# A change to a kernel

A Trainium2 kernel in raw Bass. Each change is traced through the code before it is run; then its result is given, and at the end why.

## The inputs

From the reference program:

~~~python
D_MODEL = 1024
BATCH = 1
SEQ = 256
DEPTH = 2
ATTN_HEADS = 8
ATTN_HEAD_DIM = 64
ATTN_WIDTH = ATTN_HEADS * ATTN_HEAD_DIM
IDX_HEADS = 4
IDX_HEAD_DIM = 64
MAX_TOPK = 256
Q_BLOCK = 128
HGRN_HEADS = 4
HGRN_KEY_DIM = 128
HGRN_VAL_DIM = 128
HGRN_F_WIDTH = HGRN_HEADS * HGRN_KEY_DIM
HGRN_WIDTH = HGRN_HEADS * HGRN_VAL_DIM
HGRN_CHUNK = 64
D_FF = -(-8 * D_MODEL // (3 * 256)) * 256
ROPE_THETA = 10000.0
EPS = 1e-6
IN_WIDTHS = (ATTN_WIDTH, ATTN_WIDTH, ATTN_WIDTH,
             IDX_HEADS * IDX_HEAD_DIM, IDX_HEAD_DIM, IDX_HEADS,
             HGRN_F_WIDTH, HGRN_F_WIDTH, HGRN_WIDTH, HGRN_WIDTH,
             D_MODEL, D_MODEL)
D_IN = sum(IN_WIDTHS)
DEPTH_2 = 1
D_MIX = D_MODEL
ATTN_WIDTH_2 = D_MIX // 2
HEAD_DIM = 64
N_HEADS = ATTN_WIDTH_2 // HEAD_DIM
CONV_WIDTH = D_MIX - ATTN_WIDTH_2
CONV_GROUPS = CONV_WIDTH // HEAD_DIM
CONV_K = 31
D_IN_2 = 3 * ATTN_WIDTH_2 + N_HEADS + 2 * CONV_WIDTH
D_FF_2 = int(math.ceil((8 * D_MODEL / 3) / 256) * 256)
def setup_inputs(seed=0):
    out = dict(first_inputs(seed))
    for name, value in second_inputs(seed + 1).items():
        if name != "x":
            out[name + "_2"] = value
    return out
def setup_inputs(seed=0):
    import zlib
    import numpy as np
    out = dict(_drawn_inputs(seed))
    spreads = {}
    factors = {'norm_mix': 4.07,
     'norm_ffn': 4.4,
     'q_norm': 8.0,
     'k_norm': 8.0,
     'hgrn_norm': 8.0,
     'hgrn_lower_bound': 6.234,
     'conv_b_2': 64.0,
     'conv_ln_g_2': 37.312,
     'conv_ln_b_2': 200.0,
     'mix_pre_g_2': 13.019,
     'mix_post_g_2': 34.224,
     'ffn_pre_g_2': 27.312,
     'ffn_post_g_2': 36.6,
     'ada_b_2': 4.0}
    for name, (base, spread) in spreads.items():
        noise = np.random.default_rng([zlib.crc32(name.encode()), seed]).standard_normal(out[name].shape)
        drawn = base * np.exp(spread * noise) if base else spread * noise
        out[name] = __import__('jax').numpy.asarray(drawn.astype(out[name].dtype))
    for name, factor in factors.items():
        out[name] = (out[name] * factor).astype(out[name].dtype)
    return out
~~~

## The kernel

This version passes the check below. Parts that the changes do not touch are left out, as marked.

~~~python
import math
from contextlib import ExitStack
import numpy as np
import concourse.bass as bass
from concourse import mybir
F32 = mybir.dt.float32
F32R = mybir.dt.float32r
I32 = mybir.dt.int32
U8 = mybir.dt.uint8
ALU = mybir.AluOpType
ACT = mybir.ActivationFunctionType
AX = mybir.AxisListType.X
P = 128
D = 1024
T = 256
NT = T // P
KC = D // P
DH = 64
H = 8
IH = 4
TOPK = 64
RH = 4
CH = 64
FF = 2816
FS = FF // 256
CONV_K = 31
SCALE = DH ** -0.5
EPS = 1e-6
NEG = -1e30
TAKEN = -3e38
LEVELS = (1, 2, 4, 8, 16, 32, 64)
LEVEL_UNITS = (1, 1, 0, 1, 0, 1, 0, 0)
RAW = 6
SPL = 3
UC = 256
COLS = {}
for _name, _n in (("norm_mix", 16), ("norm_ffn", 16), ("hgrn_norm", 2), ("lb", 8), ("mix_pre", 8), ("mix_post", 8),
                  ("ffn_pre", 8), ("ffn_post", 8), ("ada_b", 48), ("conv_b", 4), ("ln_g", 4), ("ln_b", 4),
                  ("c", 8), ("conv_w", 4 * CONV_K), ("b_f", 1)):
    COLS[_name] = (sum(n for _, n in COLS.values()), _n)
NPAR = sum(n for _, n in COLS.values())
CCOLS = {"ident": (0, 128), "vis": (128, 256), "inv": (384, 32), "eps": (416, 1)}
NCON = 417
W_AQ, W_AK, W_AV, W_IQ, W_IK, W_HQ, W_HF, W_HI, W_HG, W_GA, W_GB = (
    0, 512, 1024, 1536, 1792, 1860, 2372, 2884, 3396, 3908, 4932)
IKW = DH + IH
V_Q, V_K, V_V, V_F, V_VAL, V_GATE = 0, 512, 1024, 1536, 1544, 2056
PADW = T + CONV_K - 1
def ffn_units(b):
    out = []
    for i in range(FS):
        out += [("gate", b, i, UC * i, UC), ("up", b, i, FF + UC * i, UC)]
        if i:
            out.append(("down", b, i - 1, 0, 0))
    out.append(("down", b, FS - 1, 0, 0))
    return out
# ... lines 57 to 77 left out
UNITS = plan_units()
U0 = {b: min(n for n, u in enumerate(UNITS) if u[1] == b) for b in range(3)}
UOUT = {b: min(n for n, u in enumerate(UNITS) if u[:2] == ("out", b)) for b in range(3)}
UFF = {b: min(n for n, u in enumerate(UNITS) if u[:2] == ("gate", b)) for b in range(3)}
ADA_LAYER = 12
ADA_STEP = (1, 2, 3, 4, 5, 5, 6, 7, 8, 9, 9, 10)
ADA_AFTER = {UFF[b] + n: ADA_LAYER * b + j for b in range(2)
             for j, n in enumerate((3, 6, 11, 14, 17, 20, 23, 24, 26, 29, 32, 35))}
def dmas_of(m):
    return 2 if UNITS[m][0] == "merge" else 1
LANDED = []
for _m in range(len(UNITS)):
    LANDED.append((LANDED[_m - RAW] if _m >= RAW else 0) + 16 * dmas_of(_m))
def scaled_after(u):
    return u[1] < 2 and (u[2] in ("ix0", "ix1", "aq0", "aq1", "ak0", "ak1") or u[0] in ("gate", "up") and u[2] < 2)
def shifted(u):
    return u[1] == 2 and (u[2] in ("gate0", "val0") or u[0] in ("gate", "up") and u[2] == 0)
def first_half(u):
    return u[0] == "tw" and u[2][-1] == "0"
def evac_engine(u):
    kind, b, name = u[:3]
    if kind == "up":
        return "gu"
    if kind == "merge" or (kind == "out" and b < 2) or (kind == "gate" and scaled_after(u)) or name in ("val0", "val1", "f") or shifted(u):
        return "dve"
    return None if kind == "down" or first_half(u) else "act"
def plan_banks():
    count, bank, last, out = {"act": 0, "dve": 0, "gu": 0}, 0, {}, []
# ... lines 106 to 124 left out
BANKS = plan_banks()
def build(nc, a, out):
    base = (nc.sbuf_base + 31) // 32 * 32
    def at(name, shape, dt, off_kb):
        return nc.alloc_sbuf_tensor_at(name, shape, dt, offset=base + int(off_kb * 1024))[:]
# ... lines 130 to 169 left out
    AT = at("AT", [P, RH, 3, P], F32, 167)
# ... lines 171 to 190 left out
    cv = at("conv_acc", [P, 4, T], F32, 188)
    diag = [at(f"conv_diagonal{j}", [P, P], F32, (194, 155, 148, 124)[j // 8] + 0.5 * (j % 8)) for j in range(CONV_K)]
    yc_h = at("conv_out_hi", [P, 4, T], F32R, 148)
    yc_l = at("conv_out_lo", [P, 4, T], F32R, 155)
# ... lines 195 to 200 left out
    def small(name, shape, dt=F32):
        t = nc.alloc_sbuf_tensor_at(name, shape, dt, offset=top[0])[:]
        top[0] += (int(np.prod(shape[1:])) * (1 if dt == U8 else 4) + 31) // 32 * 32
        return t
# ... lines 205 to 230 left out
    def pc(name, i=0, n=1):
        o = COLS[name][0] + i
        return par[:, o:o + n]
    S = [nc.alloc_psum_tensor(f"stream{i}", [P, 512], F32)[:] for i in range(4)]
    A = [nc.alloc_psum_tensor(f"steps{i}", [P, 512], F32)[:] for i in range(4)]
    sem = nc.alloc_semaphore
    class Event:
        def __init__(self, name, n=1):
            self.sem, self.n, self.seen = sem(name), n, 0
        def at(self, b, i=0):
            return self.sem, b * self.n + i + 1
        def upto(self, b):
            return self.sem, (b + 1) * self.n
    class Lane:
        def __init__(self, name):
            self.sem, self.count, self.last = sem(name), 0, None
        def step(self):
            self.count += 1
            self.last = (self.sem, self.count)
            return self.sem, 1
        def mark(self, event):
            event.seen += 1
            self.last = (event.sem, event.seen)
            return event.sem, 1
# ... lines 255 to 257 left out
    def lo_at(m):
        return split_lo, m + 1
# ... lines 260 to 296 left out
    evac["gu"] = f_gu.sem
    c_diag, c_tap, c_pe = Event("diagonals_set", 4), Event("last_chunk_summed"), Event("last_chunk_set")
    c_rows, v_set = Event("cum_rows_set"), Event("values_set")
    c_f, c_cum, c_conv, c_ms, c_mu, c_cen, c_sq, c_var, c_rs, c_aff, c_act, c_hi, c_lo = (
        Event(n, k) for n, k in (
            ("f_parts", 1), ("cum_set", 1), ("conv_set", 1), ("conv_sum", 1), ("conv_mean", 1),
            ("conv_centred", 1), ("conv_squares", 1), ("conv_var", 1), ("conv_rstd", 1), ("conv_affine", 4),
            ("conv_silu", 4), ("conv_hi_set", 4), ("conv_lo_set", 4)))
    def name_of(m):
        return UNITS[m][2]
    def unit(b, name):
        return next(m for m, u in enumerate(UNITS) if u[1] == b and u[2] == name and u[0] in ("tm", "tw", "fm"))
    def ncols(m):
        return {"down": UC, "merge": UC}.get(UNITS[m][0], UNITS[m][4])
    def held(m):
        return 2048 if UNITS[m][0] in ("down", "merge") else (4 if UNITS[m][0] == "tw" else KC) * ncols(m)
    def bank(m, i=0):
        return S[BANKS[m][0][i]]
    def evacuated(m):
        return evac[evac_engine(UNITS[m])], BANKS[m][2]
    HEAD_ORDER = (0, 2, 1, 3, 4, 6, 5, 7)
    conv_bank = bank(UOUT[2] + 3)
    def logit_bank(B, h):
        c = (h // 2) % 2
        return B[h % 2 + 2 * (h // 4)][:, T * c:T * c + T]
    def pair_bank(i, g):
        return A[2 * ((i + 1) % 2) + g].rearrange("p (c t q) -> p c t q", c=2, t=NT)
    def pair_free(b, i, g):
        if i < 0:
            return r_diag.at(b, g)
        return r_free.at(b, 2 * i + g) if i < 5 else r_copy.at(b, 2 * (i - 5) + g)
    def heads(ap, n):
        return ap.rearrange("p t (h d) -> p t h d", h=n)
    def block_cols(w, b, c, n):
        return w[b].rearrange("(k p) n -> p k n", p=P)[:, :, c:c + n]
    def load_ada(sp, i):
        b, j = i // ADA_LAYER, i % ADA_LAYER
        if j == 0:
            sp.wait_ge(unit_done, UOUT[b])
            sp.wait_ge(*g_lo.at(b, 3))
        if i >= 2:
            sp.wait_ge(ada_summed, i - 1)
        sp.dma_start(ada_raw[i % 2].rearrange("p (k n) -> p k n", n=UC), block_cols(a["ada_w_2"], 0, UC * i, UC))\
            .then_inc(ada_landed[i % 2], 16)
# ... lines 341 to 380 left out
    def _(pe):
        cur = [0]
        def three(dst, w_h, w_l, x_h, x_l, start, stop):
            pe.matmul(dst, w_h, x_h, start=start, stop=False, skip_group_check=True)
            pe.matmul(dst, w_h, x_l, start=False, stop=False, skip_group_check=True)
            return pe.matmul(dst, w_l, x_h, start=False, stop=stop, skip_group_check=True)
        def merge_half(m, half):
            hi = wh[m % SPL].rearrange("p (k n) -> p k n", k=KC)
            lo = wl[m % SPL].rearrange("p (k n) -> p k n", k=KC)
            x_h, x_l = (yh_h, yh_l) if half else (ya_h, ya_l)
            for n in range(2):
                for k in range(4):
                    ws = (slice(None), 4 * half + k, slice(P * n, P * n + P))
                    mm = three(bank(m, half)[:, T * n:T * n + T], hi[ws], lo[ws], x_h[:, k, :], x_l[:, k, :], k == 0, k == 3)
            return mm
        def first_merges(b):
            m = cur[0]
            cur[0] += 2
            pe.wait_ge(*a_lo.upto(b))
            for i in range(2):
                pe.wait_ge(*lo_at(m + i))
                for e, c in BANKS[m + i][1]:
                    pe.wait_ge(evac[e], c)
                merge_half(m + i, 0)
            pe.wait_ge(*r_lo.at(b))
            for i in range(2):
                merge_half(m + i, 1).then_inc(unit_done, 1)
        def stream(count, before=None, between=None):
# ... lines 409 to 427 left out
                def in_order(n_out, n_in):
                    order = [(n, k) for n in range(n_out) for k in range(n_in)]
                    return sorted(order, key=lambda x: x[1] // 2) if by_pair else order
                def ready(k):
                    for x in wait.pop(k, ()):
                        pe.wait_ge(*x)
# ... lines 434 to 480 left out
        def modulation(b):
            if b == 0:
                for e, c in BANKS[ada_unit][1]:
                    pe.wait_ge(evac[e], c)
            pe.wait_ge(ada_summed, ADA_LAYER * (b + 1))
            for j in range(2 * ADA_LAYER):
                mm = pe.matmul(ada_bank[b][:, j:j + 1], ada_sum[:, j // 2, P * (j % 2):P * (j % 2) + P], ones[:, 0:1],
                               start=True, stop=True)
            mm.then_inc(ada_done, 1)
        def norm_sum(ni):
            for j in range(4):
                pe.wait_ge(*n_fold.at(ni, j))
                mm = pe.matmul(A[0][:, 0:T], ones, hn[:, 2 * j, :], start=j == 0, stop=j == 3)
            mm.then_inc(n_ms.sem, 1)
        def square_sum(ni, j):
            pe.wait_ge(*n_sq.at(ni, j))
            for k in (2 * j, 2 * j + 1):
                mm = pe.matmul(A[0][:, 0:T], ones, hn[:, k, :], start=k == 0, stop=k == KC - 1)
            if j == 3:
                mm.then_inc(n_ms.sem, 1)
        def post_sum(i):
            if i:
                pe.wait_ge(*y_copied.at(0, 0))
            for j in range(4):
                pe.wait_ge(*p_fold.at(i, j))
                mm = pe.matmul(A[0][:, 0:T], ones, hn[:, 2 * j, :], start=j == 0, stop=j == 3)
            mm.then_inc(p_ms.sem, 1)
        def normed(ni, pairs=range(4)):
            return {2 * j: [n_lo.at(ni, j)] for j in pairs}
        def gained(ni, pairs=range(4)):
            return {2 * j: [x_lo.at(ni, j)] for j in pairs}
        def transposes(dst_banks, src, ev, chunks):
            for c in range(chunks):
                for t in range(NT):
                    mm = pe.transpose(dst_banks[c // 2][:, T * (c % 2) + P * t:T * (c % 2) + P * t + P],
                                      src[:, t, P * c:P * c + P], ident)
                if c % 2 == 1 or chunks == 1:
                    mm.then_inc(ev.sem, 1)
        def attend(b, qt, free):
            n_s = P * (qt + 1)
            qs = slice(P * qt, P * qt + P)
            B = A
            for x in free:
                pe.wait_ge(*x)
            for n, h in enumerate(HEAD_ORDER):
                if (b, qt, n) == (2, 1, 4):
                    yield
                    pe.wait_ge(*a_lo.at(2, 0))
                o = DH * (h % 2)
                dst = logit_bank(B, h)[:, 0:n_s]
                if b == 2:
                    mm = pe.matmul(dst, qa[0:DH + H, h, qs], ka[0:DH + H, h, 0:n_s], start=True, stop=True)
                else:
                    mm = pe.matmul(dst, qT[o:o + DH, h // 2, qs], kT[o:o + DH, h // 2, 0:n_s], start=True, stop=True)
                if n % 2:
                    mm.then_inc(a_lg.sem, 1)
            yield
            pe.wait_ge(*a_ex.at(b, qt))
            n_t = 0
            for h in range(H):
                for s in range(qt + 1):
                    mm = pe.transpose(B[n_t // 4][:, P * (n_t % 4):P * (n_t % 4) + P], pr[:, h, P * s:P * s + P], ident)
                    n_t += 1
                    if n_t % 4 == 0:
                        mm.then_inc(a_pt.sem, 1)
            yield
            pv = B[2] if qt == 0 else B[0]
            for h in range(H):
                if h % (4 // (qt + 1)) == 0:
                    pe.wait_ge(*a_pte.at(b, (0, 2)[qt] + h // (4 // (qt + 1))))
                for s in range(qt + 1):
                    mm = pe.matmul(pv[:, DH * h:DH * h + DH], prT[:, h, s, :], v[:, s, DH * h:DH * h + DH],
                                   start=s == 0, stop=s == qt)
            mm.then_inc(a_pv.sem, 1)
            yield
            pe.wait_ge(*a_y.at(b, qt))
            dst = B[3] if qt == 0 else B[1]
            for c in range(4):
                mm = pe.transpose(dst[:, P * c:P * c + P], ytm[:, qt, P * c:P * c + P], ident)
            mm.then_inc(a_yt.sem, 1)
            yield
        def last_chunk():
            for e, c in BANKS[UOUT[2] + 3][1]:
                pe.wait_ge(evac[e], c)
            pe.wait_ge(*evacuated(unit(2, "val1")))
            for j in range(CONV_K):
                if j % 8 == 0:
                    if j:
                        yield
                    pe.wait_ge(*c_diag.at(0, j // 8))
                mm = pe.matmul(conv_bank[:, 0:T], diag[j], upad[:, 3, j:j + T], start=j == 0, stop=j == CONV_K - 1)
            mm.then_inc(c_tap.sem, 1)
            yield
        def out_block(m, k, n, x_h, x_l, kk):
            ws = (slice(None), k, slice(P * n, P * n + P))
            hi = wh[m % SPL].rearrange("p (k n) -> p k n", k=KC)
            lo = wl[m % SPL].rearrange("p (k n) -> p k n", k=KC)
            return three(bank(m)[:, T * n:T * n + T], hi[ws], lo[ws], x_h[:, kk, :], x_l[:, kk, :], k == 0 and n == 0,
                         k == KC - 1)
        def first_outs():
            m = cur[0]
            cur[0] += SPL
            pe.wait_ge(*a_lo.upto(2))
            for i in range(SPL):
                pe.wait_ge(*lo_at(m + i))
                for e, c in BANKS[m + i][1]:
                    pe.wait_ge(evac[e], c)
                for n in range(2):
                    for k in range(4):
                        out_block(m + i, k, n, ya_h, ya_l, k)
            for i in range(SPL):
                for k in range(4):
                    if i == 0:
                        pe.wait_ge(*c_lo.at(0, k))
                    for n in range(2):
                        mm = out_block(m + i, 4 + k, n, yc_h, yc_l, k)
                mm.then_inc(unit_done, 1)
# ... lines 598 to 668 left out
            pe.wait_ge(*r_k.at(b))
            pe.wait_ge(*evacuated(unit(b, "hq1")))
            pe.wait_ge(*a_lo.at(b, 1))
            for g in range(2):
                for c in range(2 * g, 2 * g + 2):
                    for t in range(NT):
                        mm = pe.matmul(pair_bank(-1, g)[:, c - 2 * g, t, :], hk[:, c, P * t:P * t + P],
                                       hq[:, c, P * t:P * t + P], start=True, stop=True)
                mm.then_inc(r_lv.sem, 1)
            for i in range(8):
                stream(LEVEL_UNITS[i])
                for g in range(2):
                    pe.wait_ge(*r_m.at(b, 2 * i + g))
                    if i:
                        pe.wait_ge(*pair_free(b, i - 2, g))
                    for c in range(2 * g, 2 * g + 2):
                        for t in range(NT if i < 7 else 1):
                            tq = t if i < 7 else 1
                            mm = pe.matmul(pair_bank(i, g)[:, c - 2 * g, t, :], hk[:, c, P * t:P * t + P],
                                           qp[:, c, P * tq:P * tq + P], start=True, stop=True)
                    mm.then_inc(r_lv.sem, 1)
            stream(1)
            pe.wait_ge(*r_free.upto(b))
            pe.wait_ge(*evacuated(unit(b, "hi1")))
            for c in range(RH):
                if c % 2 == 0:
                    pe.wait_ge(*pair_free(b, 7, c // 2))
                dst = A[2 + c // 2][:, T * (c % 2):T * (c % 2) + T]
                pe.matmul(dst, v[:, 0, P * c:P * c + P], AT[:, c, 0:2, :].rearrange("p n q -> p (n q)"), start=True,
                          stop=False, skip_group_check=True)
                mm = pe.matmul(dst[:, P:T], v[:, 1, P * c:P * c + P], AT[:, c, 2, :], start=False, stop=True,
                               skip_group_check=True)
                if c % 2:
                    mm.then_inc(r_o.sem, 1)
            for i in range(2):
                pe.wait_ge(*r_sq.at(b, i))
                pe.matmul(A[i][:, :], ones, scr[:, 2 * i:2 * i + 2, :].rearrange("p c t -> p (c t)"), start=True,
                          stop=True).then_inc(r_var.sem, 1)
            stream(1)
            first_merges(b)
            stream(2)
            stream(1, {2 * j: [g_lo.at(b, j)] for j in range(4)})
            stream(3)
            feed_forward(b)
        pe.wait_ge(*ones_set.at(0))
        mixer(0)
        mixer(1)
        pe.wait_ge(*sh_lo.at(0))
        stream(1, gained(4))
        norm_sum(4)
        stream(1)
        modulation(1)
        stream(7, normed(4))
        pe.wait_ge(*c_rows.at(0))
        pe.wait_ge(*ada_out.at(0, 1))
        first = attend(2, 0, [evacuated(unit(2, "k1"))])
        second = attend(2, 1, [a_pte.at(2, 1)])
        taps = last_chunk()
        next(first)
        stream(1)
        next(first)
        stream(1)
        next(second)
        pe.wait_ge(*evacuated(unit(2, "v1")))
        next(first)
        next(taps)
        next(first)
        next(taps)
        next(second)
        next(taps)
        next(taps)
        next(second)
        next(second)
        for k in range(4):
            pe.wait_ge(*(c_pe if k == 3 else c_conv).at(0))
            mm = pe.matmul(conv_bank[:, T:2 * T], ones, cv[:, k, :], start=k == 0, stop=k == 3)
        mm.then_inc(c_ms.sem, 1)
        next(second)
        pe.wait_ge(*c_sq.at(0))
        for k in range(4):
            mm = pe.matmul(conv_bank[:, 0:T], ones, scr[:, k, :], start=k == 0, stop=k == 3)
        mm.then_inc(c_var.sem, 1)
        first_outs()
        pe.wait_ge(*c_rs.at(0))
        stream(1)
        post_sum(0)
        feed_forward(2)
        post_sum(1)
    @block.scalar
    def _(act):
        lane = Lane("act_lane")
        cur = [0]
        act.dma_start(par, a["params"]).then_inc(gains_in, 16)
        act.dma_start(con, a["consts"]).then_inc(par_in, 16)
        act.dma_start(posi, a["positions"]).then_inc(par_in, 16)
        act.dma_start(mskf, a["masks"]).then_inc(par_in, 16)
        act.dma_start(gqk.rearrange("p l i d -> p (l i d)"), a["gqk"]).then_inc(par_in, 16)
        def f(out_, in_, func, **kw):
            return act.activation(out_, in_, func, **kw)
        def split(m):
            if m >= len(UNITS):
                return
            act.wait_ge(landed[m % RAW], LANDED[m])
            if m >= SPL:
                act.wait_ge(unit_done, m - SPL + 1)
            n = held(m)
            f(wh[m % SPL][:, 0:n], raw[m % RAW][:, 0:n], ACT.Copy).then_inc(split_hi, 1)
        def step():
            cur[0] += 1
        def split_ahead():
            split(cur[0] - 1 + SPL)
        def tick(n=1):
            for _ in range(n):
                step()
                split_ahead()
        def here():
            return cur[0] - 1
        def emptied():
            lane.last = (evac["act"], BANKS[here()][2])
            return evac["act"], 1
        def unit_in(m=None):
            act.wait_ge(unit_done, (here() if m is None else m) + 1)
        def b2(m):
            return bank(m).rearrange("p (c t) -> p c t", c=2)
        def rstd(dst, src, n, ev_in, ev_out, load=True):
            if load:
                act.preload_act_table_set("natural_log_exp_and_others")
            act.wait_ge(*ev_in)
            f(dst, src, ACT.Ln, scale=1.0 / n, bias=eps[0:dst.shape[0], :]).then_inc(*lane.step())
            act.wait_ge(*lane.last)
            f(dst, dst, ACT.Exp, scale=-0.5).then_inc(*lane.mark(ev_out))
        def shift_hi(i):
            f(xs_h[:, :, T:T + 2], mod[:, 3 * i, :].unsqueeze(2).broadcast_to([P, KC, 2]), ACT.Copy).then_inc(*lane.mark(sh_hi))
        def shifted_in(dst, m, func, event):
            act.wait_ge(*evacuated(m))
            for c in range(2):
                ins = f(dst[:, c, :], dst[:, c, :], func, bias=sbias[:, 0, c:c + 1])
                ins.then_inc(*(lane.mark(event) if c else lane.step()))
        def gained_hi(ni, g, j):
            dst = xg_h if ni < 4 else xs_h[:, :, 0:T]
            for k in (2 * j, 2 * j + 1):
                ins = f(dst[:, k, :], xT[:, k, :], ACT.Copy, scale=g(k))
                ins.then_inc(*(lane.mark(x_hi) if k % 2 else lane.step()))
        def square(ni, j):
            f(hn[:, 2 * j:2 * j + 2, :], xT[:, 2 * j:2 * j + 2, :], ACT.Square).then_inc(*lane.mark(n_sq))
        def normed_hi(ni):
            for j in range(4):
                act.wait_ge(*n_hn.at(ni, j))
                if ni < 4:
                    f(hh[:, 2 * j:2 * j + 2, :], hn[:, 2 * j:2 * j + 2, :], ACT.Copy).then_inc(*lane.mark(n_hi))
                else:
                    for k in (2 * j, 2 * j + 1):
                        ins = f(hh[:, k, :], hn[:, k, :], ACT.Identity, bias=mod[:, 3 * (ni - 4), k:k + 1])
                        ins.then_inc(*(lane.mark(n_hi) if k % 2 else lane.step()))
        def post(i, src):
            for j in range(4):
                ins, ready, ev = src(j)
                if j == 3:
                    act.preload_act_table_set("natural_log_exp_and_others")
                act.wait_ge(*ready)
                f(hn[:, 2 * j:2 * j + 2, :], ins, ACT.Square).then_inc(*lane.mark(p_sq))
# ... lines 830 to 835 left out
        def attend(b, qt):
            n_s = P * (qt + 1)
            B = A
            act.wait_ge(*a_mx.at(b, qt))
            for h in range(H):
                ins = f(pr[:, h, 0:n_s], pr[:, h, 0:n_s], ACT.Exp, scale=SCALE, bias=mx[:, qt, h:h + 1],
                        accum_out=den[:, qt, h:h + 1])
                if h == H - 1:
                    ins.then_inc(*lane.mark(a_ex))
                else:
                    ins.then_inc(*lane.step())
            yield
            n_b = 2 * (qt + 1)
            for i in range(n_b):
                act.wait_ge(*a_pt.at(b, (0, 2)[qt] + i))
                if qt == 0:
                    dst = prT[:, 4 * i:4 * i + 4, 0, :]
                else:
                    dst = prT[:, 2 * i:2 * i + 2, :, :].rearrange("p h s q -> p (h s) q")
                f(dst, B[i].rearrange("p (n q) -> p n q", n=4), ACT.Copy).then_inc(*lane.mark(a_pte))
            yield
            act.wait_ge(*a_yt.at(b, qt))
            src = (B[3] if qt == 0 else B[1]).rearrange("p (c q) -> p c q", c=4)
            f(ya_h[:, :, P * qt:P * qt + P], src, ACT.Copy).then_inc(*lane.mark(a_hi))
            yield
# ... lines 861 to 889 left out
        def wide_evac(dst, c=0):
            for t in range(NT):
                how = dict(scale=rs_t[:, t:t + 1]) if scaled_after(UNITS[here()]) else {}
                ins = f(dst[:, t, :], bank(here(), t)[:, c:c + dst.shape[2]], ACT.Copy, **how)
                ins.then_inc(*(emptied() if t == NT - 1 else lane.step()))
        def mixer(b, x_ready):
# ... lines 896 to 905 left out
            if b:
                split_ahead()
            else:
                split(2)
                act.wait_ge(par_in, 64)
            step()
            split_ahead()
            rstd(rs, A[0][:, 0:T], D, n_ms.at(2 * b), n_rs)
            if b == 0:
# ... lines 915 to 924 left out
            wide_evac(ikw[:, :, 0:IKW], UC)
            split_ahead()
            if b == 0:
                f(cact, pc("c", 0, 8), ACT.Silu).then_inc(*lane.mark(cact_set))
# ... lines 929 to 999 left out
            def evac_copy(dst):
                tick()
                unit_in()
                f(dst, b2(here()), ACT.Copy).then_inc(*emptied())
# ... lines 1004 to 1038 left out
                f(halves[i], halves[i], ACT.Exp, scale=-0.5).then_inc(*lane.mark(r_rs))
            evac_copy(gates.pop(0))
            act.wait_ge(*r_y.at(b))
            f(yh_h, scr, ACT.Copy).then_inc(*lane.mark(r_hi))
            act.wait_ge(*evacuated(unit(b, "gb3")))
            f(gb, gb, ACT.Sigmoid).then_inc(*lane.mark(g_sig))
            for j in range(4):
                tick()
                act.wait_ge(*g_mix.at(b, j))
                f(hh[:, 2 * j:2 * j + 2, :].rearrange("p c t -> p (c t)"), mixa[j % 2], ACT.Copy).then_inc(*lane.mark(g_hi))
            for j in range(4):
                step()
                act.wait_ge(*evacuated(UOUT[b] + j))
                gained_hi(2 * b + 1, lambda k: pc("norm_ffn", 8 * b + k), j)
                split_ahead()
                square(2 * b + 1, j)
            feed_forward(b)
        def qk_rstd(b, i):
            rstd(qss[:, i, :], qss[:, i, :], DH, qk_ss.at(b, i), qk_rs, load=b == 0 and i == 0)
        act.wait_ge(gains_in, 16)
        mixer(0, lambda j: (x_in[j], 16))
        mixer(1, lambda j: x_new.at(0, j))
        act.wait_ge(*gains_set.at(0))
        shift_hi(0)
        for j in range(4):
            act.wait_ge(*x_new.at(1, j))
            gained_hi(4, lambda k: gain[:, 0, k:k + 1], j)
            if j:
                square(4, j - 1)
        square(4, 3)
        split_ahead()
        rstd(rs, A[0][:, 0:T], D, n_ms.at(4), n_rs)
        def diagonals(n):
            for j in range(8 * n, min(8 * n + 8, CONV_K)):
                o = COLS["conv_w"][0] + CONV_K * 3 + j
                ins = f(diag[j], ident, ACT.Copy, scale=par[:, o:o + 1])
                ins.then_inc(*(lane.mark(c_diag) if j in (7, 15, 23, CONV_K - 1) else lane.step()))
        tick()
        normed_hi(4)
        shifted_in(sgate, here(), ACT.Sigmoid, v_sig)
        tick(2)
        act.preload_act_table_set("natural_log_exp_and_others")
        unit_in()
        z = bank(here())[0:8, 0:T]
        bf = pc("b_f")[0:8, :]
        f(lfa, z, ACT.Abs, bias=bf).then_inc(*lane.step())
        act.wait_ge(*lane.last)
        f(lfa, lfa, ACT.Exp, scale=-1.0).then_inc(*lane.step())
        act.wait_ge(*lane.last)
        f(lfa, lfa, ACT.Ln, bias=1.0).then_inc(*lane.mark(c_f))
        tick()
        unit_in()
        act.wait_ge(*v_set.at(0))
        f(sgate, b2(here()), ACT.Sigmoid).then_inc(*emptied())
        tick()
        act.wait_ge(ada_done, 2)
        f(qa[DH:DH + H], ident[DH:DH + H, DH:DH + H].unsqueeze(2).broadcast_to([H, H, T]), ACT.Copy).then_inc(*lane.step())
        act.wait_ge(*c_cum.at(0))
        f(ka[DH:DH + H], lfa.unsqueeze(1).broadcast_to([H, H, T]), ACT.Copy, scale=-1.0 / SCALE).then_inc(*lane.mark(c_rows))
        act.wait_ge(*n_lo.upto(4))
        for i, dst in enumerate((qa, ka)):
            for j in range(2):
                step()
                unit_in()
                for n in range(2):
                    ins = f(dst[0:DH, 4 * j + n:4 * j + 4:2, :], b2(here())[DH * n:DH * n + DH], ACT.Copy)
                    ins.then_inc(*(emptied() if n else lane.step()))
                split_ahead()
                if not (i and j):
                    diagonals(2 * i + j)
        first, second = attend(2, 0), attend(2, 1)
        next(first)
        diagonals(3)
        for j in range(2):
            tick()
            unit_in()
            f(v[:, :, UC * j:UC * j + UC], b2(here()), ACT.Copy).then_inc(*emptied())
            if j == 0:
                next(first)
        next(first)
        next(second)
        act.wait_ge(*c_tap.at(0))
        f(cv[:, 3, :], conv_bank[:, 0:T], ACT.Identity, bias=pc("conv_b", 3)).then_inc(*lane.mark(c_pe))
        next(second)
        act.wait_ge(*c_ms.at(0))
        f(rs, conv_bank[:, T:2 * T], ACT.Copy, scale=1.0 / 512).then_inc(*lane.mark(c_mu))
        next(second)
        act.wait_ge(*c_cen.at(0))
        f(scr, cv, ACT.Square).then_inc(*lane.mark(c_sq))
        act.preload_act_table_set("natural_log_exp_and_others")
        rstd(rs, conv_bank[:, 0:T], 512, c_var.at(0), c_rs)
        for c in range(4):
            act.wait_ge(*c_aff.at(0, c))
            f(cv[:, c, :], cv[:, c, :], ACT.Silu, bias=pc("ln_b", c)).then_inc(*lane.mark(c_act))
            act.wait_ge(*lane.last)
            f(yc_h[:, c, :], cv[:, c, :], ACT.Copy).then_inc(*lane.mark(c_hi))
        post(0, lambda j: (b2(UOUT[2] + j), (unit_done, UOUT[2] + j + 1), (evac["act"], 1)))
        act.wait_ge(*gains_set.at(1))
        shift_hi(1)
        for j in range(4):
            act.wait_ge(*x2_new.at(0, j))
            gained_hi(5, lambda k: gain[:, 1, k:k + 1], j)
            square(5, j)
        tick()
        feed_forward(2)
        post(1, lambda j: (A[j].rearrange("p (c t) -> p c t", c=2),
                           d_part.at(2, j) if j < 3 else (unit_done, len(UNITS)), None))
    @block.vector
    def _(dve):
        lane = Lane("dve_lane")
        cur = [0]
        tt, ts_, stt = dve.tensor_tensor, dve.tensor_scalar, dve.scalar_tensor_tensor
        def split(m):
            if m >= len(UNITS):
                return
            dve.wait_ge(split_hi, m + 1)
            if m >= SPL:
                dve.wait_ge(unit_done, m - SPL + 1)
            n = held(m)
            tt(wl[m % SPL][:, 0:n], raw[m % RAW][:, 0:n], wh[m % SPL][:, 0:n].bitcast(F32), ALU.subtract)\
                .then_inc(split_lo, 1)
            lane.last = lo_at(m)
        def step():
            cur[0] += 1
        def split_ahead():
            split(cur[0] - 1 + SPL)
        def tick(n=1):
            for _ in range(n):
                step()
                split_ahead()
        def here():
            return cur[0] - 1
        def unit_in(m=None):
            dve.wait_ge(unit_done, (here() if m is None else m) + 1)
        def emptied():
            lane.last = (evac["dve"], BANKS[here()][2])
            return evac["dve"], 1
        def fold(j, squares, done):
            dve.wait_ge(*squares)
            tt(hn[:, 2 * j, :], hn[:, 2 * j, :], hn[:, 2 * j + 1, :], ALU.add).then_inc(*lane.mark(done))
        def shift_lo(i):
            dve.wait_ge(*sh_hi.at(i))
            tt(xs_l[:, :, T:T + 2], mod[:, 3 * i, :].unsqueeze(2).broadcast_to([P, KC, 2]),
               xs_h[:, :, T:T + 2].bitcast(F32), ALU.subtract).then_inc(*lane.mark(sh_lo))
        def shifted_evac(dst, i, done):
            unit_in()
            for c in range(2):
                tt(dst[:, c, :], bank(here(), c)[:, 0:T], rs, ALU.mult).then_inc(*lane.step())
            for c in range(2):
                ins = dve.tensor_copy(sbias[:, i, c:c + 1], bank(here(), c)[:, T:T + 1])
                ins.then_inc(*(emptied() if c and done else lane.step()))
        def gained_lo(ni, g, j):
            hi, lo = (xg_h, xg_l) if ni < 4 else (xs_h[:, :, 0:T], xs_l[:, :, 0:T])
            dve.wait_ge(*x_hi.at(ni, j))
            for k in (2 * j, 2 * j + 1):
                ins = stt(lo[:, k, :], xT[:, k, :], g(k), hi[:, k, :].bitcast(F32), ALU.mult, ALU.subtract)
                ins.then_inc(*(lane.mark(x_lo) if k % 2 else lane.step()))
        def squares_folded(ni, pairs=range(4)):
            for j in pairs:
                fold(j, n_sq.at(ni, j), n_fold)
        def scaled_evac(dst):
            unit_in()
            tt(dst, bank(here()).rearrange("p (c t) -> p c t", c=2), rs.unsqueeze(1).broadcast_to([P, 2, T]), ALU.mult)\
                .then_inc(*emptied())
        def normalise(ni, g, shift=None):
            def low(j):
                dve.wait_ge(*n_hi.at(ni, j))
                if shift:
                    for k in (2 * j, 2 * j + 1):
                        ins = stt(hl[:, k, :], hn[:, k, :], shift(k), hh[:, k, :].bitcast(F32), ALU.add, ALU.subtract)
                        ins.then_inc(*(lane.mark(n_lo) if k % 2 else lane.step()))
                    return
                tt(hl[:, 2 * j:2 * j + 2, :], hn[:, 2 * j:2 * j + 2, :], hh[:, 2 * j:2 * j + 2, :].bitcast(F32),
                   ALU.subtract).then_inc(*lane.mark(n_lo))
# ... lines 1213 to 1219 left out
        def modulation(b):
            n = 2 * ADA_LAYER
            dve.wait_ge(ada_done, b + 1)
            flat = mod.rearrange("p j c -> p (j c)")[:, n * b:n * b + n]
            tt(flat, ada_bank[b][:, 0:n], pc("ada_b", n * b, n), ALU.add).then_inc(*lane.mark(ada_out))
        def rotate(x, n, cos, sin):
            xs, rt = heads(x, n), heads(rot[:, :, 0:n * DH], n)
            c = cos.unsqueeze(2).broadcast_to([P, NT, n, DH])
            s = sin.unsqueeze(2).broadcast_to([P, NT, n, DH])
            tt(rt[:, :, :, 0:32], xs[:, :, :, 32:64], s[:, :, :, 0:32], ALU.mult).then_inc(*lane.step())
            tt(rt[:, :, :, 32:64], xs[:, :, :, 0:32], s[:, :, :, 32:64], ALU.mult).then_inc(*lane.step())
            dve.wait_ge(*lane.last)
            tt(xs, xs, c, ALU.mult).then_inc(*lane.step())
            dve.wait_ge(*lane.last)
            return xs, rt
        def qk(b, i, x):
            dve.wait_ge(*qk_sq.at(b, i))
            dve.tensor_reduce(qss[:, i, :], qsq.rearrange("p t (h d) -> p (t h) d", h=H), AX, ALU.add).then_inc(*lane.mark(qk_ss))
            xs, rt = rotate(x, H, tcos[:, i], tsin[:, i])
            tt(x, x, rot, ALU.add).then_inc(*lane.step())
            dve.wait_ge(*qk_rs.at(b, i))
            dve.wait_ge(*lane.last)
            x3 = x.rearrange("p t (h d) -> p (t h) d", h=H)
            tt(x3, x3, qss[:, i, :].unsqueeze(2).broadcast_to([P, NT * H, DH]), ALU.mult).then_inc(*lane.mark(qk_rot))
# ... lines 1244 to 1272 left out
        def attend(b, qt, bias):
            n_s = P * (qt + 1)
            B = A
            if qt:
                dve.wait_ge(*a_pt.at(b, 1))
            for n, h in enumerate(HEAD_ORDER):
                if (b, qt, n) == (2, 1, 4):
                    yield
                if n % 2 == 0:
                    dve.wait_ge(*a_lg.at(b, 4 * qt + n // 2))
                dve.tensor_tensor_reduce(pr[:, h, 0:n_s], logit_bank(B, h)[:, 0:n_s], bias,
                                            1.0, TAKEN, ALU.add, ALU.max, mx[:, qt, h:h + 1]).then_inc(*lane.step())
            dve.wait_ge(*lane.last)
            ts_(mx[:, qt, :], mx[:, qt, :], -SCALE, None, ALU.mult).then_inc(*lane.mark(a_mx))
            yield
            dve.wait_ge(*a_ex.at(b, qt))
            dve.reciprocal(den[:, qt, :], den[:, qt, :]).then_inc(*lane.step())
            dve.wait_ge(*lane.last)
            dve.wait_ge(*a_pv.at(b, qt))
            pv = B[2] if qt == 0 else B[0]
            tt(ytm[:, qt, :].rearrange("p (h d) -> p h d", h=H), pv.rearrange("p (h d) -> p h d", h=H),
                      den[:, qt, :].unsqueeze(2).broadcast_to([P, H, DH]), ALU.mult).then_inc(*lane.mark(a_y))
            yield
            dve.wait_ge(*a_hi.at(b, qt))
            src = (B[3] if qt == 0 else B[1]).rearrange("p (c q) -> p c q", c=4)
            qs = slice(P * qt, P * qt + P)
            tt(ya_l[:, :, qs], src, ya_h[:, :, qs].bitcast(F32), ALU.subtract).then_inc(*lane.mark(a_lo))
            yield
        def halves(ap, h):
            v_ = ap.rearrange("p c (n two h) -> p c n two h", two=2, h=h)
            return v_[:, :, :, 0, :], v_[:, :, :, 1, :]
        def longer_blocks(i):
            first, second = halves(blk[i], 1)
            tt(blk[i + 1].unsqueeze(3), first, second, ALU.mult).then_inc(*lane.step())
        def longer_decay(b, i, g):
            h = 2 ** i
            gs = slice(2 * g, 2 * g + 2)
            first, second = halves(blk[i][:, gs, :], 1)
            q2 = halves(qp[:, gs, :], h)[1]
            k1 = halves(hk[:, gs, :], h)[0]
            shape = [P, 2, T // (2 * h), h]
            dve.wait_ge(*r_lv.at(b, 2 + 2 * i + g))
            tt(q2, q2, first.broadcast_to(shape), ALU.mult).then_inc(*lane.step())
            tt(k1, k1, second.broadcast_to(shape), ALU.mult).then_inc(*lane.mark(r_m))
        def take(b, i, g):
            dve.wait_ge(*r_lv.at(b, 2 + 2 * i + g))
            dve.wait_ge(*pair_free(b, i - 1, g))
            mask = msk[:, i, :].unsqueeze(1).unsqueeze(1).broadcast_to([P, 2, NT, P])
            dve.copy_predicated(AT[:, 2 * g:2 * g + 2, 0:3:2, :], mask, pair_bank(i, g)).then_inc(*lane.mark(r_free))
        def sum_ada(i):
            dve.wait_ge(ada_landed[i % 2], 16 * (i // 2 + 1))
            w = ada_raw[i % 2].rearrange("p (k n) -> p k n", n=UC)
            acc = ada_sum[:, i % ADA_LAYER, :]
            ts_(acc, w[:, 0, :], cact[:, 0:1], None, ALU.mult).then_inc(*lane.step())
            for k in range(1, KC):
                dve.wait_ge(*lane.last)
                ins = stt(acc, w[:, k, :], cact[:, k:k + 1], acc, ALU.mult, ALU.add)
                ins.then_inc(*(lane.step() if k < KC - 1 else (ada_summed, 1)))
        def feed_forward(b):
# ... lines 1332 to 1335 left out
            for i in range(FS):
# ... lines 1337 to 1339 left out
                if shift:
                    dve.wait_ge(*n_rs.at(5))
                    shifted_evac(sg[i].rearrange("p (c t) -> p c t", c=2), 0, True)
                    normalise(5, lambda k: gain[:, 1, k:k + 1], lambda k: mod[:, 3, k:k + 1])
                split_ahead()
                if late:
                    if i == 0:
# ... lines 1347 to 1383 left out
        def mixer(b):
# ... lines 1385 to 1410 left out
            dve.wait_ge(*lane.last)
            split_ahead()
            normalise(2 * b, lambda k: pc("norm_mix", 8 * b + k))
            if b == 0:
# ... lines 1415 to 1492 left out
            for j in range(4):
# ... lines 1494 to 1504 left out
                tt(hl[:, gs, :].rearrange("p c t -> p (c t)"), mixa[j % 2],
                          hh[:, gs, :].rearrange("p c t -> p (c t)").bitcast(F32), ALU.subtract).then_inc(*lane.mark(g_lo))
                split_ahead()
            for j in range(4):
                step()
# ... lines 1510 to 1512 left out
                gained_lo(2 * b + 1, lambda k: pc("norm_ffn", 8 * b + k), j)
                split_ahead()
            squares_folded(2 * b + 1)
            feed_forward(b)
# ... lines 1517 to 1529 left out
            squares_folded(2 * b + 2)
            split_ahead()
        def post(i, g):
            dve.wait_ge(*p_rs.at(i))
            for c in range(KC):
                if c % 2 == 0 and c:
                    dve.wait_ge(*lane.last)
                stt(ytmp[:, c % 2, :], y2[:, c, :], g(c), rs, ALU.mult, ALU.mult).then_inc(*lane.step())
                if c % 2:
                    dve.wait_ge(*lane.last)
                    x = xT[:, c - 1:c + 1, :]
                    tt(x, x, ytmp, ALU.add).then_inc(*lane.mark(x2_new))
                    if i == 0 and c > 1:
                        gained_lo(5, lambda k: gain[:, 1, k:k + 1], c // 2 - 1)
# ... lines 1544 to 1594 left out
        def setup_tables():
            dve.wait_ge(*rope_trig.at(0))
            dve.tensor_copy(cosT[:, :, 32:64], cosT[:, :, 0:32]).then_inc(*lane.step())
            ts_(sinT[:, :, 0:32], sinT[:, :, 32:64], -1.0, None, ALU.mult).then_inc(*lane.step())
            dve.wait_ge(*lane.last)
        dve.memset(ones, 1.0).then_inc(*lane.mark(ones_set))
        dve.wait_ge(gains_in, 16)
        mixer(0)
        mixer(1)
        step()
        dve.wait_ge(*n_rs.at(4))
        shifted_evac(sgate, 0, True)
        normalise(4, lambda k: gain[:, 0, k:k + 1], lambda k: mod[:, 0, k:k + 1])
        split_ahead()
        dve.memset(upad[:, :, 0:CONV_K - 1], 0.0).then_inc(*lane.step())
        ts_(vis, vis, -NEG, None, ALU.add).then_inc(*lane.step())
        def conv(taps, chunks):
            for j in taps:
                for c in chunks:
                    o = COLS["conv_w"][0] + CONV_K * c + j
                    w, src = par[:, o:o + 1], upad[:, c, j:j + T]
                    if j == 0:
                        ts_(cv[:, c, :], src, w, pc("conv_b", c), ALU.mult, ALU.add).then_inc(*lane.step())
                    else:
                        dve.wait_ge(lane.sem, lane.count + 1 - len(chunks))
                        ins = stt(cv[:, c, :], src, w, cv[:, c, :], ALU.mult, ALU.add)
                        ins.then_inc(*(lane.mark(c_conv) if j == CONV_K - 1 and c == 2 else lane.step()))
        step()
        shifted_evac(cv[:, 2:4, :], 1, True)
        dve.wait_ge(*lane.last)
        dve.wait_ge(*v_sig.at(0))
        for c in range(2):
            ins = stt(upad[:, c, CONV_K - 1:PADW], cv[:, 2 + c, :], sbias[:, 1, c:c + 1], sgate[:, c, :], ALU.add, ALU.mult)
            ins.then_inc(*(lane.mark(v_set) if c else lane.step()))
        dve.wait_ge(*lane.last)
        conv(range(0, 1), (0, 1))
        split_ahead()
        conv(range(1, 7), (0, 1))
        modulation(1)
        dve.wait_ge(*lane.last)
        ts_(gain[:, 1, :], mod[:, 4, :], 1.0, None, ALU.add).then_inc(*lane.step())
        tt(gain[:, 2, :], mod[:, 2, :], pc("mix_post", 0, 8), ALU.mult).then_inc(*lane.step())
        tt(gain[:, 3, :], mod[:, 5, :], pc("ffn_post", 0, 8), ALU.mult).then_inc(*lane.step())
        dve.wait_ge(*lane.last)
        tt(gain[:, 1, :], gain[:, 1, :], pc("ffn_pre", 0, 8), ALU.mult).then_inc(*lane.mark(gains_set))
        tick()
        unit_in()
        m = here()
        dve.wait_ge(*c_f.at(0))
        ts_(lfm, bank(m)[0:8, 0:T], pc("b_f")[0:8, :], 0.0, ALU.add, ALU.min).then_inc(*emptied())
        dve.wait_ge(*lane.last)
        tt(lfm, lfm, lfa, ALU.subtract).then_inc(*lane.step())
        dve.wait_ge(*lane.last)
        for t in range(NT):
            s = slice(P * t, P * t + P)
            dve.tensor_tensor_scan(lfa[:, s], ones[0:8, :], lfm[:, s], lfa[:, P * t - 1:P * t] if t else 0.0,
                                      ALU.mult, ALU.add).then_inc(*(lane.mark(c_cum) if t else lane.step()))
            dve.wait_ge(*lane.last)
        conv(range(7, 10), (0, 1))
        tick()
        conv(range(10, 16), (0, 1))
        tick()
        unit_in()
        dve.wait_ge(*evacuated(here() - 1))
        tt(upad[:, 2:4, CONV_K - 1:PADW], bank(here()).rearrange("p (c t) -> p c t", c=2), sgate, ALU.mult)\
            .then_inc(*emptied())
        conv(range(16, 20), (0, 1))
        tick()
        conv(range(20, 24), (0, 1))
        tick()
        conv(range(24, 28), (0, 1))
        tick()
        conv(range(28, CONV_K), (0, 1))
        tick()
        conv(range(0, 4), (2,))
        first, second = (attend(2, qt, vis[:, T - P * (qt + 1):T]) for qt in range(NT))
        next(first)
        conv(range(4, 8), (2,))
        tick()
        conv(range(8, 14), (2,))
        next(second)
        next(first)
        tick()
        conv(range(14, 20), (2,))
        next(first)
        conv(range(20, 24), (2,))
        next(second)
        conv(range(24, CONV_K), (2,))
        next(second)
        dve.wait_ge(*c_mu.at(0))
        dve.wait_ge(*c_pe.at(0))
        tt(cv, cv, rs.unsqueeze(1).broadcast_to([P, 4, T]), ALU.subtract).then_inc(*lane.mark(c_cen))
        next(second)
        dve.wait_ge(*c_rs.at(0))
        for c in range(4):
            stt(cv[:, c, :], cv[:, c, :], pc("ln_g", c), rs, ALU.mult, ALU.mult).then_inc(*lane.mark(c_aff))
        for c in range(4):
            dve.wait_ge(*c_hi.at(0, c))
            tt(yc_l[:, c, :], cv[:, c, :], yc_h[:, c, :].bitcast(F32), ALU.subtract).then_inc(*lane.mark(c_lo))
        for j in range(4):
            if j < 3:
                tick()
            fold(j, p_sq.at(0, j), p_fold)
        shift_lo(1)
        post(0, lambda c: gain[:, 2, c:c + 1])
        gained_lo(5, lambda k: gain[:, 1, k:k + 1], 3)
        tick()
        feed_forward(2)
        for j in range(4):
            fold(j, p_sq.at(1, j), p_fold)
        post(1, lambda c: gain[:, 3, c:c + 1])
    ctx.close()
def _params(i):
    def cols(x):
        return np.ascontiguousarray(x).reshape(-1, P).T
    conv = np.concatenate([np.ascontiguousarray(i["conv_w_2"][0]).T.reshape(4, P, CONV_K)[c] for c in range(4)], axis=1)
    b_f = np.zeros((P, 1), np.float32)
    b_f[0:H, 0] = i["b_f_2"][0]
    parts = [cols(i[n]) for n in ("norm_mix", "norm_ffn", "hgrn_norm", "hgrn_lower_bound", "mix_pre_g_2",
                                  "mix_post_g_2", "ffn_pre_g_2", "ffn_post_g_2", "ada_b_2", "conv_b_2",
                                  "conv_ln_g_2", "conv_ln_b_2", "c_2")]
    return np.ascontiguousarray(np.concatenate(parts + [conv, b_f], axis=1))
def _constants():
    con = np.zeros((P, NCON), np.float32)
    con[:, 0:P] = np.eye(P)
    q, s = np.arange(P)[:, None], np.arange(P)[None, :]
    con[:, 128:256] = NEG
    con[:, 256:384] = np.where(s <= q, NEG, 2 * NEG)
    con[:, 384:416] = (10000.0 ** (-np.arange(0, DH, 2) / DH)).astype(np.float32)
    con[:, 416] = EPS
    masks = np.zeros((P, len(LEVELS), P), np.float32)
    for n, h in enumerate(LEVELS):
        key, query = q, s
        masks[:, n, :] = (key // (2 * h) == query // (2 * h)) & (key // h % 2 == 0) & (query // h % 2 == 1)
    return con, masks.reshape(P, -1)
_WEIGHTS = ["w_in", "w_proj_attn", "w_proj_hgrn", "w_out", "w_ffn_in", "w_ffn_out", "w_in_2", "w_o_2",
            "w_ffn_in_2", "w_ffn_out_2", "ada_w_2"]
def kernel(**inputs):
    from concourse import bacc
    from concourse.bass_utils import run_bass_kernel_spmd
    i = {k: np.asarray(x) for k, x in inputs.items()}
    con, masks = _constants()
    gqk = np.stack([i["q_norm"], i["k_norm"]], axis=1).reshape(1, -1)
    arrays = {
        "x": np.ascontiguousarray(i["x"][0].T),
        "params": _params(i),
        "consts": con,
        "masks": masks,
        "positions": np.ascontiguousarray(i["positions"].reshape(NT, P).T),
        "gqk": np.ascontiguousarray(np.broadcast_to(gqk, (P, gqk.shape[1]))),
    }
    for name in _WEIGHTS:
        arrays[name] = np.ascontiguousarray(i[name])
    nc = bacc.Bacc("TRN2", target_bir_lowering=False, num_devices=1)
    aps = {k: nc.dram_tensor("in_" + k, x.shape, mybir.dt.from_np(x.dtype), kind="ExternalInput").ap()
           for k, x in arrays.items()}
    out = nc.dram_tensor("out", (D, T), F32, kind="ExternalOutput").ap()
    build(nc, aps, out)
    r = run_bass_kernel_spmd(nc, [{"in_" + k: x for k, x in arrays.items()}], core_ids=[0])
    return np.ascontiguousarray(r.results[0]["out"].T)[None]
~~~

## The check

Each version is built for the chip and then run in the instruction-level simulator with its race detector on. The run must end, and the outputs must be finite and agree with the reference within bounds. A version can fail by a data race, a semaphore race, a deadlock, NaN or inf, wrong values, a read of memory that it has not written, or a refusal by the build. The simulator fills memory that was never written with NaN and refuses most reads of bytes that still belong to an earlier tile.

## Change 1, to the kernel above

~~~diff
--- before.py
+++ after.py
@@ -738,9 +738,9 @@
         next(taps)
         next(taps)
         next(second)
-        next(second)
+        pe.wait_ge(*c_pe.at(0))
+        pe.wait_ge(*c_conv.at(0))
         for k in range(4):
-            pe.wait_ge(*(c_pe if k == 3 else c_conv).at(0))
             mm = pe.matmul(conv_bank[:, T:2 * T], ones, cv[:, k, :], start=k == 0, stop=k == 3)
         mm.then_inc(c_ms.sem, 1)
         next(second)
@@ -748,6 +748,7 @@
         for k in range(4):
             mm = pe.matmul(conv_bank[:, 0:T], ones, scr[:, k, :], start=k == 0, stop=k == 3)
         mm.then_inc(c_var.sem, 1)
+        next(second)
         first_outs()
         pe.wait_ge(*c_rs.at(0))
         stream(1)
@@ -1108,13 +1109,14 @@
                     diagonals(2 * i + j)
         first, second = attend(2, 0), attend(2, 1)
         next(first)
-        diagonals(3)
         for j in range(2):
-            tick()
+            step()
             unit_in()
             f(v[:, :, UC * j:UC * j + UC], b2(here()), ACT.Copy).then_inc(*emptied())
             if j == 0:
                 next(first)
+                diagonals(3)
+            split_ahead()
         next(first)
         next(second)
         act.wait_ge(*c_tap.at(0))
@@ -1122,11 +1124,10 @@
         next(second)
         act.wait_ge(*c_ms.at(0))
         f(rs, conv_bank[:, T:2 * T], ACT.Copy, scale=1.0 / 512).then_inc(*lane.mark(c_mu))
-        next(second)
         act.wait_ge(*c_cen.at(0))
         f(scr, cv, ACT.Square).then_inc(*lane.mark(c_sq))
-        act.preload_act_table_set("natural_log_exp_and_others")
         rstd(rs, conv_bank[:, 0:T], 512, c_var.at(0), c_rs)
+        next(second)
         for c in range(4):
             act.wait_ge(*c_aff.at(0, c))
             f(cv[:, c, :], cv[:, c, :], ACT.Silu, bias=pc("ln_b", c)).then_inc(*lane.mark(c_act))
@@ -1664,26 +1665,27 @@
         tick()
         conv(range(24, 28), (0, 1))
         tick()
-        conv(range(28, CONV_K), (0, 1))
-        tick()
-        conv(range(0, 4), (2,))
         first, second = (attend(2, qt, vis[:, T - P * (qt + 1):T]) for qt in range(NT))
         next(first)
-        conv(range(4, 8), (2,))
-        tick()
-        conv(range(8, 14), (2,))
+        conv(range(28, CONV_K), (0, 1))
+        conv(range(0, 18), (2,))
         next(second)
         next(first)
-        tick()
-        conv(range(14, 20), (2,))
+        conv(range(18, 22), (2,))
         next(first)
-        conv(range(20, 24), (2,))
+        conv(range(22, 26), (2,))
         next(second)
-        conv(range(24, CONV_K), (2,))
-        next(second)
+        conv(range(26, CONV_K), (2,))
+        step()
+        split_ahead()
+        step()
+        split_ahead()
+        step()
         dve.wait_ge(*c_mu.at(0))
         dve.wait_ge(*c_pe.at(0))
         tt(cv, cv, rs.unsqueeze(1).broadcast_to([P, 4, T]), ALU.subtract).then_inc(*lane.mark(c_cen))
+        split_ahead()
+        next(second)
         next(second)
         dve.wait_ge(*c_rs.at(0))
         for c in range(4):
~~~

### Trace

1. Hunks in order.
 - PE tail: `next(second)` (the qt 1 `pv` products) goes from before the mean products to after them. `c_pe` and `c_conv` are both awaited up front. The mean still goes to `conv_bank[:, T:2T]`.
 - PE: the fifth `next(second)` (y transposes into `A[1]`) moves behind the variance products.
 - ACT loop over v0, v1: `tick()` becomes `step()` with a trailing `split_ahead()`. `diagonals(3)` moves behind the qt 0 `prT` copies.
 - ACT tail: the last `next(second)` moves behind `rstd`, and one table preload goes. Touches `rs`, `scr`, `ya_h`.
 - DVE: three ticks move behind the chunk 2 taps, and the split of taps for chunk 2 changes. Centring precedes the last two `next(second)`.

2. Generator counts.
 - PE `attend(2,1)` has five pieces: four heads, four more heads, transposes, pv, y transposes. The new text has three calls before the mean, one after it and one after the variance, so five.
 - ACT has three pieces (exp, prT, ya_h): two before `c_ms`, one after `rstd`.
 - DVE has four: one after taps 0..17, one after 22..25, two after centring.
 - No piece is lost.

3. Weight splits on DVE. Let u be the index of gate0 of block 2. The steps give f = u+2, gate1 = u+3, val1 = u+4, q0..k1 = u+5..u+8, v0 = u+9, v1 = u+10, and the outs from u+11.
 - The kept tick after taps 24..27 stands at u+7 and splits u+10, which is v1. So v0 and v1 have their low parts before the first logits reduction, and both PE `stream(1)` calls can run.
 - The moved splits are u+11, u+12 and u+13, the first three outs. `split(m)` waits for `unit_done` m-2, which means k1, v0 and v1 done. All three are streamed before PE reaches the late attention pieces.
 - Their only printed consumer is `first_outs`, through `lo_at(m + i)`. The third split comes after centring and before the wait on `a_pv`. Three steps were removed and three added, so later `here()` values agree.

4. Can a high part be overwritten before the late low split reads it? `wh[(u+11) % 3]` is rewritten by ACT `split(u+14)`, which waits for `unit_done` u+12, the end of the first out. That out waited for `lo_at(u+11)`. The same chain holds for the next two slots. The load queue's wait on raw slots is left out; by the six-slot ring, loads that reuse u+11's slot are for u+17, needed much later.

5. ACT splits. `split(u+12)` waits for v0 done and `split(u+13)` for v1 done, exactly what `unit_in()` has already awaited. Moving them behind the evacuation adds no wait to the v path. The `prT` copies need `a_pt`, which PE signals from the piece before v1's stream.

6. `diagonals(3)`: the four marks keep their order, and the last makes `c_diag` 4. PE needs that at j = 24, in the fourth `next(taps)`. ACT reaches it after v0 and the first transposes, both earlier on PE. The region is 124..127.5 KB; the write only becomes later. The earlier text placed it before the qt 0 `prT` writes and read it after them, so `prT` could not have shared it.

7. Is there a cycle in the tail?
 - DVE signals `a_mx` for qt 1 before taps 26..30. ACT then does the exp, waits `c_tap`, and marks `c_pe`. PE does the third piece after `a_ex`, and ACT copies `prT`.
 - DVE finishes tap 30 (`c_conv`). PE has both events and gives `c_ms`, ACT gives `c_mu`, DVE gives `c_cen`, ACT gives `c_sq`.
 - PE meanwhile ran pv with `a_pte` available, which gives `a_pv`. It takes `c_sq` and gives `c_var`. ACT finishes `rstd` (`c_rs`). DVE needs `a_pv` for `a_y`, and PE transposes for `a_yt`. ACT gives `a_hi`, DVE `a_lo`, PE enters `first_outs`.
 - Every wait points to an earlier item, so there is no cycle.

8. Convolution waits. `conv` waits for `lane.count + 1 - len(chunks)`.
 - At tap 28, chunk 0, the eight reductions and the mx path have raised the lane count far past tap 27, so the accumulator is ready. At tap 28, chunk 1, the wait excludes only the chunk 0 step just issued.
 - For chunk 2 every tap waits for the full count. At tap 18 the count includes tap 17, which stepped the same lane before the reductions and the reciprocal.
 - `c_conv` from tap 30 of chunk 2 thus also covers chunks 0 and 1. `cv[:, 2:4]` as val0 scratch was consumed long before.

9. PSUM. The mean writes the same bank that ACT reads for `cv[:, 3, :]`. The Trainium skill's PSUM page makes two engines on one bank and quadrant a collision, whatever the columns. The new `c_pe` wait before k = 0 puts ACT's read first. ACT's read of the mean precedes `c_sq` in its own chain: `c_mu`, centring, `c_cen`, Square. So the variance writes are ordered behind it. `c_var` orders the Ln read, and the fourth bank's out waits `c_rs`.

10. Attention banks. pv goes to `A[0]`, and h = 0 waits for the `a_pte` of `B[0]`. The y transposes go to `A[1]`, after pv has waited for all four `a_pte` marks. ACT's read of `A[1]` follows `a_yt`, and DVE's follows `a_hi`. While ACT runs Ln on `conv_bank`, PE writes only `A[1]`.

11. `rs`: the mean is written, DVE reads it and marks `c_cen`, and ACT writes the variance result only after `c_var`. The dropped preload duplicates the one inside `rstd`, whose `load` defaults to True.

12. `scr`: earlier the Square came after `a_yt`, with `prT`, `v` and `ytm` already consumed. Now it waits only for `c_cen`, so it may run beside pv (reads `prT`, `v`) and before DVE's write of `ytm`. Does `scr` share bytes with any of these? The addresses are in the left-out lines of `build`. Under distinct ranges the accesses do not touch. An overlap would be a race, but no printed line shows one.

13. Weighing: counts, splits, events and banks all close. The riskiest new access is the Square into `scr` beside the qt 1 products; `c_cen` closes it toward `cv`, while its address separation cannot be read. The riskiest shared-bank access, the mean products, is closed by `pe.wait_ge(*c_pe.at(0))`. The forecast is a pass, with a data race through an unseen overlap as the remaining risk.

Verdict before the run: it passes the check (chance of passing: 77 in 100).

### Result

The version passed the check. It also gave the right result on a Trainium2 chip.

## Why change 1 passed

A near version failed with a data race:

~~~text
PsumBankConflict: PSUM bank conflict (core 0): Activation READ(stream0) and the earlier PE WRITE(stream0) both use PSUM bank 0, partitions 0-31, and nothing orders them: the earlier instruction is PE instruction #6781 and engine Activation is only synchronized with PE instructions through #6763.
Prior Instruction I-7903 :  PE Matmult wait:S[conv_set]>=1 out=[dt.float32@stream0_set+256:[[512, 128], [1, 256]]] in=[dt.float32@conv_acc_129_set+256:[[1024, 128], [1, 256]], dt.float32@ones_172_set:[[128, 128], [1, 128]]] start_tensor_calc=False stop_tensor_calc=False tile_size=(128, 128) tile_position=(0, 0) 
[cut]
~~~

From that version to this one:

~~~diff
--- before.py
+++ after.py
@@ -739,6 +739,7 @@
         next(taps)
         next(second)
+        pe.wait_ge(*c_pe.at(0))
+        pe.wait_ge(*c_conv.at(0))
         for k in range(4):
-            pe.wait_ge(*(c_pe if k == 3 else c_conv).at(0))
             mm = pe.matmul(conv_bank[:, T:2 * T], ones, cv[:, k, :], start=k == 0, stop=k == 3)
         mm.then_inc(c_ms.sem, 1)
~~~

The easiest place to break is `conv_bank`. ACT reads `conv_bank[:, 0:T]` into `cv[:, 3, :]` and marks `c_pe`, while PE puts the mean sums into `conv_bank[:, T:2 * T]` of the same bank. Before the change, the `next(second)` ahead of the mean products waited for `a_pte` marks that ACT makes only after that read, so the qt 1 value products shielded the bank. The change moves them behind the mean. What keeps order now is `pe.wait_ge(*c_pe.at(0))` ahead of the loop.

The near version kept `pe.wait_ge(*(c_pe if k == 3 else c_conv).at(0))`, so k = 0, 1 and 2 needed only `c_conv`. Its message names a PE Matmult with `wait:S[conv_set]>=1`, output `stream0_set+256`, against `Activation READ(stream0)` in bank 0. The column offset 256 is T, the mean's half, and the input is `conv_acc`. The message cuts off before the Activation instruction; it is likely the `cv[:, 3, :]` copy.

The rule comes from the message and from the Trainium skill's PSUM page: two engines on one bank and quadrant collide even at disjoint columns.

The trace in hindsight. The forecast was right. Step 9 decided it: the mean shares a bank with ACT's read, and the `c_pe` wait before k = 0 orders them. Two details in step 8 are false, without effect on its conclusion. "the eight reductions and the mx path have raised the lane count": only the eight reductions call `lane.step()`; the scaling of `mx` marks `a_mx`. "For chunk 2 every tap waits for the full count": tap 0 takes the `ts_` branch and has no wait; taps 1 to 30 do. Step 12 rested on left-out addresses of `scr`; the simulator's pass reports no conflict there. Step 4's load waits were left out too. The chip run gave right values, which does not by itself prove the addresses apart.

To carry over. When work is moved away from between two users of one PSUM bank, check whether its waits were what ordered another engine's read before the next matmul, and that the first matmul of the group, not just the last, waits for that read even at disjoint columns.
